# A change to a kernel

A Trainium2 kernel in raw Bass. Each change is traced through the code before it is run; then its result is given, and at the end why.

## The inputs

From the reference program:

~~~python
D_MODEL = 1024
BATCH = 1
SEQ = 1024
DEPTH = 1
GRID_W = 64
CTX_LEN = 256
EPS = 1e-6
CONV_CH = 256
CONV_WIDTH = 31
GDN_HEADS = 4
GDN_DK = 64
GDN_DV = 64
GDN_WIDTH = GDN_HEADS * GDN_DV
GDN_QKV = 2 * GDN_HEADS * GDN_DK + GDN_WIDTH
SHORT_CONV = 5
GDN_CHUNK = 64
HEAD_DIM = 64
ATTN_Q_HEADS = 8
ATTN_KV_HEADS = 2
ATTN_GROUP = ATTN_Q_HEADS // ATTN_KV_HEADS
ATTN_WIDTH = ATTN_Q_HEADS * HEAD_DIM
Q_BLOCK = 128
ROPE_THETA = 10000.0
MIX_WIDTH = CONV_CH + GDN_WIDTH + ATTN_WIDTH
N_GROUPS = 4
EXPERTS_PER_GROUP = 8
N_EXPERTS = N_GROUPS * EXPERTS_PER_GROUP
TOP_K = 2
D_EXPERT = 512
MOE_BLOCK = 128
IN_SIZES = (GDN_QKV, 2 * GDN_HEADS, 2 * GDN_HEADS,
            ATTN_KV_HEADS * HEAD_DIM, ATTN_KV_HEADS * HEAD_DIM,
            CONV_CH, CONV_CH, GDN_WIDTH, ATTN_WIDTH)
CTX_STATE_COLS = GDN_QKV + 4 * GDN_HEADS + 2 * ATTN_KV_HEADS * HEAD_DIM
D_IN = CTX_STATE_COLS + 2 * CONV_CH + GDN_WIDTH + ATTN_WIDTH
kernel_name = "hybrid_conv_deltanet_gqa_hmoe_dit"
~~~

The reference program's inputs, by name, type and shape:

~~~text
x: float32 [1, 1024, 1024]
c: float32 [1, 1024]
ctx: float32 [1, 256, 1024]
c_ctx: float32 [1024]
mod_w: float32 [1, 1024, 6144]
mod_b: float32 [1, 6144]
norm1_g: float32 [1, 1024]
norm2_g: float32 [1, 1024]
w_in: float32 [1, 1024, 2320]
conv_dw_w: float32 [1, 31, 256]
conv_dw_b: float32 [1, 256]
conv_ln_g: float32 [1, 256]
conv_ln_b: float32 [1, 256]
conv_pw_w: float32 [1, 256, 256]
conv_pw_b: float32 [1, 256]
gdn_conv_w: float32 [1, 5, 768]
gdn_a_log: float32 [1, 2, 4]
gdn_dt_bias: float32 [1, 2, 4]
gdn_norm_g: float32 [1, 64]
attn_q_norm_g: float32 [1, 64]
attn_k_norm_g: float32 [1, 64]
w_out: float32 [1, 1024, 1024]
router_group_w: float32 [1, 1024, 4]
router_group_b: float32 [1, 4]
router_expert_w: float32 [1, 1024, 32]
router_expert_b: float32 [1, 32]
expert_w_gate: float32 [1, 32, 1024, 512]
expert_w_up: float32 [1, 32, 1024, 512]
expert_w_down: float32 [1, 32, 512, 1024]
final_norm_g: float32 [1024]
~~~

## The kernel

This version passes the check below. Parts that the changes do not touch are left out, as marked.

~~~python
from contextlib import ExitStack
import concourse.bass as bass
from concourse import mybir
F32 = mybir.dt.float32
F32R = mybir.dt.float32r
I32 = mybir.dt.int32
U32 = mybir.dt.uint32
ALU = mybir.AluOpType
ACT = mybir.ActivationFunctionType
AX = mybir.AxisListType
P = 128
D = 1024
KT = D // P
L, LC = 1024, 256
NT, NCT = L // P, LC // P
TA = NT + NCT
TOK = L + LC
EPS = 1e-6
NH, HD = 4, 64
# ... lines 20 to 45 left out
    same = p // 64 == f // 64
    earlier = p < f
# ... lines 48 to 53 left out
    row = np.repeat(np.arange(L // 64), 64).astype(np.float32)
# ... lines 55 to 66 left out
def trunk(nc, x, c, ctx_in, c_ctx, mod_w, mod_b, norm1_g, norm2_g, w_in,
# ... lines 68 to 72 left out
    with ctx:
# ... lines 74 to 85 left out
        psum = ctx.enter_context(nc.psum_tensor("psum", [P, 8, 512], F32))
        def at(kb, *dims, dt=F32):
            n = 1
            for d in dims:
                n *= d
            o = int(kb * 256)
            v = arena[:, o:o + n] if o < CUT else small[:, o - CUT:o - CUT + n]
            if dt != F32:
                v = v.bitcast(dt)
            if len(dims) == 2:
                v = v.rearrange("p (a b) -> p a b", a=dims[0])
            elif len(dims) == 3:
                v = v.rearrange("p (a b c) -> p a b c", a=dims[0], b=dims[1])
            elif len(dims) == 4:
                v = v.rearrange("p (a b c d) -> p a b c d", a=dims[0], b=dims[1], c=dims[2])
            return v
# ... lines 102 to 179 left out
        s2_kt, s2_ktv, s2_ktl, s2_zo, s2_zk, s2_zero, s2_idr = (
            sem("s2_" + n) for n in ("kt", "ktv", "ktl", "zo", "zk", "zero", "idr"))
# ... lines 182 to 220 left out
        def evac_jobs(eng, me, n0, n1):
            for n in range(n0, n1):
# ... lines 223 to 228 left out
                if kind == "xT":
                    a0, na = GROUPS[i]
                    dst, src = hT[:, j, a0 * P:(a0 + na) * P], b[:, 0:na * P]
                    if e == "A":
                        nc.scalar.activation(dst, src, ACT.Copy).then_inc(done, 1)
# ... lines 234 to 250 left out
                elif kind == "kv":
                    nc.scalar.activation(ab[:, i, :], b[:, 0:16], ACT.Copy)
# ... lines 253 to 261 left out
                if e == "A":
                    nc.scalar.activation(dst, src, ACT.Copy).then_inc(done, 1)
# ... lines 264 to 333 left out
        def queries(act, n):
# ... lines 335 to 337 left out
            nc.scalar.activation(qT2[n % 4], psum[:, MISC, :], ACT.Copy).then_inc(s2_qt, 1)
# ... lines 339 to 363 left out
        def row_out(act, n):
# ... lines 365 to 367 left out
            nc.scalar.activation(qTm[n % 4], psum[:, MISC, :], ACT.Copy).then_inc(s2_rowv, 1)
# ... lines 369 to 371 left out
        def _(sp):
# ... lines 373 to 387 left out
            def x_in(a):
                src = ctx_in[0, a * P:(a + 1) * P, :] if a < NCT else x[0, (a - NCT) * P:(a - NCT + 1) * P, :]
# ... lines 390 to 471 left out
        def _(act):
# ... lines 473 to 494 left out
            for j in range(2, 4):
                last = nc.scalar.activation(modrow[0:2, j * 512:(j + 1) * 512], psum[32 * j:32 * j + 2, 0, :], ACT.Copy)
# ... lines 497 to 509 left out
            nc.scalar.activation(idr, ident, ACT.Copy).then_inc(s2_idr, 1)
            act.wait_ge(s_ssk, 1)
            nc.scalar.activation(ssh[:, 64:84], ssh[:, 64:84], ACT.Sqrt, bias=eps_h[:, 0:1], scale=1.0 / HD).then_inc(s_stdk, 1)
            def keys_out(g0):
                for g in range(g0, g0 + 3):
# ... lines 515 to 517 left out
                    nc.scalar.activation(kTh[:, v, o:o + w], psum[:, g % 3, 0:w], ACT.Copy).then_inc(s2_ktv, 1)
# ... lines 519 to 543 left out
        def _(dve):
# ... lines 545 to 652 left out
            nc.vector.tensor_copy(kn[:, 0:NCT], ksrc[:, 0:NCT])
            for t in range(NT):
                sn = ropet[:, t, 64:128].rearrange("p (a b c) -> p a b c", a=2, b=2)
                for hf in range(2):
                    nc.vector.tensor_tensor(rotated(ktmp[:, t])[:, :, :, hf, :], rotated(ksrc[:, NCT + t])[:, :, :, 1 - hf, :],
                                            sn[:, :, hf, :].unsqueeze(1).broadcast_to([P, KVH, 2, 16]), ALU.mult)
                last = nc.vector.tensor_tensor(kn[:, NCT + t], ksrc[:, NCT + t],
                                               ropet[:, t, 0:64].unsqueeze(1).broadcast_to([P, KVH, HD]), ALU.mult)
            link(last)
            link(nc.vector.tensor_tensor(kn[:, NCT:], kn[:, NCT:], ktmp[:, 0:NT], ALU.add))
# ... lines 663 to 693 left out
        def _(pe):
# ... lines 695 to 748 left out
            for n, (kind, i, j, e) in enumerate(jobs):
                if kind != "xT":
# ... lines 751 to 761 left out
                    for k in range(KT):
# ... lines 763 to 777 left out
                        else:
                            c0, m = (0, 256) if kind == "z" else (256, 512)
                            a = NCT + i
# ... lines 781 to 804 left out
                if n in (J_Q + 2, J_Q + 3):
# ... lines 806 to 808 left out
                    for g in range(3 * (n - J_Q - 2), 3 * (n - J_Q - 2) + 3):
# ... lines 810 to 812 left out
                        for i_ in range(KCH[ch][1] // P):
                            for r in (slice(0, 64), slice(64, 128)):
# ... lines 815 to 862 left out
        def _(dve):
# ... lines 864 to 873 left out
            def inverse(p, half_):
# ... lines 875 to 878 left out
                c_ = slice(256 * half_, 256 * half_ + 256)
# ... lines 880 to 903 left out
        def _(act):
# ... lines 905 to 915 left out
            def raw_out(p):
                hh, m = divmod(p, QH // 2)
                act.wait_ge(s2_pv, KTL * (p + 1))
                nc.scalar.activation(attnT[:, m, hh * 512:(hh + 1) * 512], psum[:, 7, :], ACT.Copy).then_inc(s2_ev, 1)
# ... lines 920 to 944 left out
        def _(pe):
            def scores(p, j, b):
# ... lines 947 to 953 left out
                keys = slice(j * P, (j + 1) * P)
# ... lines 955 to 981 left out
                for k in range(2):
                    last = nc.tensor.matmul(psum[:, MISC, :], wpw[:, k, m * P:(m + 1) * P],
                                            cacc[:, k, hh * 512:(hh + 1) * 512], start=k == 0, stop=k == 1)
                last.then_inc(s2_pwm, 1)
            def for_next(p, i):
                scores_for_max(pe, heads_of(p + 1)[i // 4], i % 4)
            pe.wait_ge(s2_pw, 16)
            for p in range(PAIRS):
                more = p + 1 < PAIRS
                for jj in range(KTL // 2):
                    scores(p, 2 * jj, 0)
                    scores(p, 2 * jj + 1, 0)
                    if more:
                        if jj == 0:
                            turn(pe, heads_of(p + 1)[0])
                        else:
                            for_next(p, (0, 2, 4, 7)[jj - 1])
                    scores(p, 2 * jj, 1)
                    scores(p, 2 * jj + 1, 1)
                    if p and jj == 1:
                        denominators(p - 1)
                    if more and jj == 3:
                        for_next(p, 5)
                    if p < 4 and jj == 4:
                        pointwise(p)
                    if jj:
                        values(p, 2 * jj - 2)
                        values(p, 2 * jj - 1)
                    elif p:
                        values(p - 1, KTL - 2)
                        values(p - 1, KTL - 1)
                    if more:
                        if jj == 0:
                            turn(pe, heads_of(p + 1)[1])
                        elif jj < 4:
                            for_next(p, (1, 3, 6)[jj - 1])
                        if jj == 3:
                            if p:
                                pe.wait_ge(s2_rec, 2 * p)
                            max_row(pe, 2 * p + 2)
                        if jj == 4:
                            if p < 4:
                                pe.wait_ge(s2_out, p + 1)
                            max_row(pe, 2 * p + 3)
            values(PAIRS - 1, KTL - 2)
            values(PAIRS - 1, KTL - 1)
            denominators(PAIRS - 1)
        middle.close()
        retire_semaphores()
        tok = at(41, TA, 3, NH, HD)
        u_all = at(71, TA, 2, NH, HD)
        wT_all = at(91, TA, NH, P)
        qgT_all = at(115, NT, NH, P)
        pT_all = at(0, NT, 2, NH * HD)
        zs = at(141, NT, 256)
        XT_all, Ln_all, X_all = at(71, TA, 8, HD), at(91, TA, 8, HD), at(111, TA, 8, HD)
        m_inc, m_low, m_16 = at(16, 2, HD), at(16.5, HD), at(16.75, HD)
        sqt = at(131, 2, 512)
        gU, decay = (at(131, 2, NH, HD), at(171, 2, NH, HD)), at(133, 2, 8, HD)
        kb, tmp = at(149, 8, HD), at(151, 1024)
        kqT, kbT = at(155, 2, 4, P), at(159, 2, 4, P)
        dlow, dinc = at(163, 2, 8, HD), at(167, 2, 8, HD)
        M_, WT_ = at(171, 2, 8, HD), at(175, 2, 8, HD)
        kvb = at(179, 2, NH, P)
        qg = at(183, NH, 2, HD)
        sysL = at(185, TA // 2, 16, 16)
        sysX, sysXT = (at(179, 4, 16, 16), at(138, 1, 16, 16)), (at(175, 4, 16, 16), at(137, 1, 16, 16))
        m_pre = at(187, 2, P)
        onesf, m_same = at(140, P), at(140.5, P)
        arow, dtrow = at(193, 8), at(193.03125, 8)
        gnr = at(193.0625, HD)
        AB = TA * 16
        o = 194.75
        gx, gy, gz = at(o + .625, TA, 2, NH), at(o + .9375, TA, 2, NH), at(o + 1.25, TA, 2, NH)
        beta, bexp = at(o + 1.5625, TA, 2, NH), at(o + 1.875, TA, 2, NH)
        gam, egam, ekd = at(o + 2.1875, TA, 2, NH), at(o + 2.5, TA, 2, NH), at(o + 2.8125, TA, 2, NH)
        glb = at(o + 3.125, 2, TA, NH)
        ssn = at(o + 3.4375, TA * 8)
        oss = at(o + 4.0625, NT * NH)
        e2 = at(o + 4.1875, 2)
# ... lines 1062 to 1068 stand in the diff
        gdnT = at(57, 2, L)
        low_h = nc.dram_tensor("low_blocks", (TA, P, 512), F32)
        inv_h = nc.dram_tensor("inverse_blocks", (2, 8, TA, 8 * 256), F32)
        low_dram, inv_dram = low_h.ap(), inv_h.ap()
        EARLY_K = (0, 1, 4, 5, 6, 7)
        early_mix = [convT[:, 0], convT[:, 1]] + [attnT[:, k] for k in range(4)]
        early_w = ([at(kb, 512) for kb in (201, 203, 205, 190.5, 127, 129)],
                   [at(kb, 512) for kb in (155, 157, 159, 161, 149, 163)])
        EARLY1 = 5
        EARLY = [(t, 0) for t in range(NT)] + [(t, 1) for t in range(EARLY1)]
        NE0 = 5
        NEK = len(EARLY_K)
        EARLY_BANK = (6, 7, 7, 7, 7, 0, 1, 6, 7, 0, 1, 6, 7)
        early_dram = nc.dram_tensor("early_out", (2, L, 512), F32).ap()
        def early_y(e):
            return at(123 + 2 * (e % 2), 512) if e < NE0 else at((167, 133)[e % 2], 512)
        def early_rows_of(e):
            t, hh = EARLY[e]
            return early_dram[hh, t * P:(t + 1) * P, :]
        third = ExitStack()
        b3 = third.enter_context(nc.Block())
        def sems(names):
            return (sem("s3_" + n) for n in names.split())
        s3_cst, s3_row, s3_one, s3_unit, s3_clear = sems("cst row one unit clear")
        s3_tr, s3_tra, s3_trd = sems("tr tra trd")
        s3_v, s3_a = sems("v a")
        s3_x, s3_sig, s3_abs, s3_g, s3_sq, s3_ssn, s3_stdn, s3_norm = sems("x sig abs g sq ssn stdn norm")
        s3_pre, s3_prev, s3_gl, s3_eg = sems("pre prev gl eg")
        s3_kb, s3_kq, s3_kqv, s3_gU, s3_gb, s3_E, s3_abd, s3_D = sems("kb kq kqv gU gb E abd D")
        s3_dlow, s3_dinc, s3_G, s3_Q, s3_L, s3_PT = sems("dlow dinc G Q L PT")
        s3_low = [sem("s3_low0"), sem("s3_low1")]
        s3_sys, s3_base, s3_back, s3_inv = ([sem(f"s3_{n}{g}") for g in range(2)] for n in ("sys", "base", "back", "inv"))
        s3_M, s3_WT, s3_WTv, s3_RT, s3_RX, s3_XT, s3_X = sems("M WT WTv RT RX XT X")
        s3_R32, s3_T0, s3_T1 = sems("R32 T0 T1")
        s3_ew0, s3_ew1, s3_ep, s3_ey = sems("ew0 ew1 ep ey")
        s3_esp, s3_est = ([sem(f"s3_{n}{i}") for i in range(2)] for n in ("esp", "est"))
        s3_kvb, s3_qg, s3_qgt, s3_w, s3_u, s3_wv, s3_uv, s3_qgv = sems("kvb qg qgt w u wv uv qgv")
        SLOTS = ((0, 4), (4, 1))
        LAST_TILE = (8, TA)
        def lat(t):
            return t >= NCT
        def group(t):
            return 0 if t < LAST_TILE[0] else 1
        def half(c_):
            return slice(64 * c_, 64 * c_ + 64)
        def heads(v):
            return v.unsqueeze(2).broadcast_to([v.shape[0], NH, HD])
        def wide(v):
            return v.rearrange("p d h -> p (d h)").unsqueeze(2).broadcast_to([P, 8, HD])
        def both(v):
            return v.unsqueeze(1).broadcast_to([P, 2, NH, HD])
        def parity(v, hp):
            return v.rearrange("p (d a b) n -> p d a b n", d=2, b=2)[:, :, :, hp, :]
        def bank(b):
            return psum[:, b, :].rearrange("p (a n) -> p a n", n=HD)
        def inverse_back(eng, g, n):
            s0, ns = SLOTS[g]
            for s in range(ns):
                for half_ in range(2):
                    t = 2 * (s0 + s) + half_
                    eng.dma_start(inv_dram[n, :, t], (sysXT, sysX)[n][g][64 * half_:64 * half_ + 64, s]).then_inc(s3_back[g], 16)
        def inverse_in(eng, g, n):
            s0, ns = SLOTS[g]
            v = (XT_all, X_all)[n]
            for m in range(8):
                rows = bass.AP(inv_h, ((n * 8 + m) * TA + 2 * s0) * 8 * 256, [[16, 16], [256, 16 * ns], [1, 16]])
                j = m % 4 * 16
                eng.dma_start(v[16 * m:16 * m + 16, 2 * s0:2 * s0 + 2 * ns, :, j:j + 16].rearrange("p t a j -> p (t a) j"),
                              rows).then_inc(s3_inv[g], 16)
        @b3.sync
        def _(sp):
            sp.dma_start(arow, drow(gdn_a_log)).then_inc(s3_row, 16)
            sp.dma_start(dtrow, drow(gdn_dt_bias)).then_inc(s3_row, 16)
            sp.dma_start(gnr, drow(gdn_norm_g)).then_inc(s3_row, 16)
            for w, k in zip(early_w[0], EARLY_K):
                sp.dma_start(w, w_out[0, k * P:(k + 1) * P, 0:512]).then_inc(s3_ew0, 16)
            sp.dma_start(m_pre, cst[:, M_PRE * P:(M_PRE + 2) * P].rearrange("p (a n) -> p a n", a=2)).then_inc(s3_cst, 16)
            sp.dma_start(m_same, cst[:, M_SAME * P:(M_SAME + 1) * P]).then_inc(s3_cst, 16)
            sp.dma_start(at(16, 4 * HD), cst[:, M_NARROW:M_NARROW + 4 * HD]).then_inc(s3_cst, 16)
            def collect(t):
# ... lines 1149 to 1187 left out
        def _(pool):
# ... lines 1189 to 1205 left out
            def masked_decay(t):
# ... lines 1207 to 1211 left out
                if lat(t):
                    if lat(t - 2):
                        pool.wait_ge(s3_PT, t - 1 - NCT)
# ... lines 1215 to 1238 left out
            def products(t):
# ... lines 1240 to 1247 left out
                if lat(t):
                    if t > NCT:
                        pool.wait_ge(s3_qgt, t - NCT)
# ... lines 1251 to 1276 left out
        def _(act):
# ... lines 1278 to 1281 left out
            def tokens(t):
                act.wait_ge(s3_tr, 2 * t + 1)
                nc.scalar.activation(tok[:, t, 0:2].rearrange("p a h d -> p (a h d)"), psum[:, 2 * t % 4, :], ACT.Copy
# ... lines 1285 to 1302 left out
            def transposed(t):
                act.wait_ge(s3_kq, t + 1)
                if t >= 2:
                    act.wait_ge(s3_G, t - 1)
                    if lat(t - 2):
                        act.wait_ge(s3_Q, t - 1 - NCT)
                na = 4 if lat(t) else 2
                nc.scalar.activation(kqT[:, t % 2, 0:na], psum[:, 0, 0:na * P].rearrange("p (a n) -> p a n", a=na), ACT.Copy)
                nc.scalar.activation(kbT[:, t % 2], psum[:, 1, :].rearrange("p (a n) -> p a n", a=4), ACT.Copy
# ... lines 1312 to 1317 left out
            def early_sums(e):
# ... lines 1319 to 1322 left out
                nc.scalar.activation(early_y(e), psum[:, EARLY_BANK[e], :], ACT.Copy).then_inc(s3_ey, 1)
# ... lines 1324 to 1336 left out
            for t in range(1, TA):
# ... lines 1338 to 1341 left out
                if t <= 5:
                    zeros = ident[:, 0:HD].unsqueeze(1).unsqueeze(1).broadcast_to([P, 2, 8, HD])
                    nc.scalar.activation(XT_all[:, 2 * t - 2:2 * t], zeros, ACT.Copy, scale=0.0).then_inc(s3_clear, 1)
# ... lines 1345 to 1363 left out
            def merged(t, level):
                act.wait_ge(s3_WT, 2 * t + 1 + level)
                for c_ in range(2):
                    last = nc.scalar.activation(WT_[half(c_), t % 2], bank(4 * (t % 2) + c_)[half(c_)], ACT.Copy)
                last.then_inc(s3_WTv, 1)
            def corner(t):
                act.wait_ge(s3_R32, t + 1)
                for c_ in range(2):
                    r = slice(64 * c_ + 32, 64 * c_ + 64)
                    last = nc.scalar.activation(X_all[r, t, 4:8, 0:32], bank(4 * (t % 2) + 2 + c_)[r, 4:8, 0:32], ACT.Copy)
                last.then_inc(s3_T1, 1)
            def outputs(t):
                act.wait_ge(s3_w, t + 1)
                if lat(t):
                    act.wait_ge(s3_qgt, t + 1 - NCT)
                b0 = 4 * (t % 2)
                for c_ in range(2):
                    last = nc.scalar.activation(wT_all[:, t, :, half(c_)], bank(b0 + c_)[:, 0:4], ACT.Copy)
                last.then_inc(s3_wv, 1)
                if lat(t):
                    act.wait_ge(s3_u, t + 1)
                    for i in range(2):
                        last = nc.scalar.activation(qgT_all[:, t - NCT, 2 * i:2 * i + 2],
                                                    psum[:, b0 + i, 256:512].rearrange("p (h n) -> p h n", h=2), ACT.Copy)
# ... lines 1388 to 1396 left out
        def _(dve):
# ... lines 1398 to 1441 left out
            def spans(t):
                dve.wait_ge(s3_gb, t + 1)
                if t >= 2:
                    dve.wait_ge(s3_dlow, t - 1)
                    if lat(t - 2):
                        dve.wait_ge(s3_dinc, t - 1 - NCT)
# ... lines 1448 to 1460 left out
            def scores(t):
                dve.wait_ge(s3_Q, t + 1 - NCT)
                dve.wait_ge(s3_dinc, t + 1 - NCT)
                for hp in range(2):
                    last = nc.vector.tensor_tensor(
                        parity(pT_all[:, t - NCT].rearrange("p d (h n) -> p (d h) n", n=HD), hp),
# ... lines 1467 to 1514 left out
            def corner(t):
                dve.wait_ge(s3_R32, t + 1)
                for c_ in range(2):
                    r = slice(64 * c_, 64 * c_ + 32)
# ... lines 1519 to 1535 left out
        def _(pe):
# ... lines 1537 to 1610 left out
            def gram(t):
# ... lines 1612 to 1627 left out
                if t == NCT:
                    pe.wait_ge(s3_gl, 4)
                    pe.wait_ge(s3_prev, 2)
                else:
                    pe.wait_ge(s3_PT, t - NCT)
# ... lines 1633 to 1660 left out
            def first(t):
# ... lines 1662 to 1667 left out
                if t == 1:
                    pe.wait_ge(s3_ey, len(EARLY))
                    pe.wait_ge(s3_PT, NT)
                    pe.wait_ge(s3_E, TA)
                if t >= 2:
                    pe.wait_ge(s3_wv, t - 1)
                    if lat(t - 2):
                        pe.wait_ge(s3_qgv, t - 1 - NCT)
                blocks(b0, t, M_[:, t % 2], XT_all[:, t]).then_inc(s3_WT, 1)
            def second(t):
                b0 = 4 * (t % 2)
                pe.wait_ge(s3_WTv, 2 * t + 1)
                if t >= 2:
                    pe.wait_ge(s3_uv, t - 1)
                blocks(b0, t, X_all[:, t], WT_[:, t % 2]).then_inc(s3_RT, 1)
                blocks(b0 + 2, t, WT_[:, t % 2], X_all[:, t]).then_inc(s3_RX, 1)
            def third_(t):
                pe.wait_ge(s3_XT, t + 1)
                blocks(4 * (t % 2), t, Ln_all[:, t], XT_all[:, t]).then_inc(s3_WT, 1)
            def fourth_(t):
                b0 = 4 * (t % 2)
                pe.wait_ge(s3_WTv, 2 * t + 2)
                pe.wait_ge(s3_X, t + 1)
                blocks(b0 + 2, t, X_all[:, t], WT_[:, t % 2], range(4))
                blocks(b0 + 2, t, WT_[:, t % 2], X_all[:, t], range(4, 8)).then_inc(s3_R32, 1)
            def outputs(t):
                b0 = 4 * (t % 2)
                pe.wait_ge(s3_T0, t + 1)
                pe.wait_ge(s3_T1, t + 1)
                pe.wait_ge(s3_kvb, t + 1)
                def inverse_t(d, h, r):
                    return XT_all[r, t, h] if d == 0 else X_all[r, t, 4 + h]
                for d in range(2):
                    for h in range(NH):
                        for c_ in range(2):
                            r = half(c_)
                            last = nc.tensor.matmul(psum[half(d), b0 + c_, h * HD:(h + 1) * HD], kvb[r, d, h, 0:64],
                                                    inverse_t(d, h, r), start=True, stop=True)
                last.then_inc(s3_w, 1)
                if lat(t):
                    pe.wait_ge(s3_qg, t + 1 - NCT)
                    for h in range(NH):
                        o = 256 + h % 2 * P
                        last = nc.tensor.transpose(psum[:, b0 + h // 2, o:o + P], qg[:, h].rearrange("p d n -> p (d n)"), ident)
                    last.then_inc(s3_qgt, 1)
                for d in range(2):
                    for h in range(NH):
                        for c_ in range(2):
                            r = half(c_)
                            a = 4 * d + h
                            last = nc.tensor.matmul(psum[r, b0 + 2 + c_, a * HD:(a + 1) * HD], inverse_t(d, h, r),
                                                    kvb[r, d, h, 64:128], start=True, stop=True)
                last.then_inc(s3_u, 1)
            first(0)
            second(0)
            for t in range(TA):
                third_(t)
                if t + 1 < TA:
                    first(t + 1)
                fourth_(t)
                if t + 1 < TA:
                    second(t + 1)
                outputs(t)
        third.close()
        retire_semaphores()
        STEPS = 2 * TA
        wo_kb = (133, 137, 149, 153, 173, 177, 181, 189)
        wo = [at(kb, D) for kb in wo_kb]
        x1 = at(65, NT, D)
        gate1 = at(97, D)
        xr = at(101, NT, D)
        early_in = at(157, NT, 512), at(0, EARLY1, 512)
        ORDER4 = [(t, 1) for t in range(EARLY1, NT)] + [(t, 1) for t in range(EARLY1)] + [(t, 0) for t in range(NT)]
        BOTH4 = [max(ORDER4.index((t, hh)) for hh in range(2)) + 1 for t in range(NT)]
        def chunk_of(i, d):
            g = i if d == 0 else (3 - i if i < 4 else 23 - i)
            return g // 2, g % 2
        xn = [at(4 * t if t < 4 else 25 + 4 * t, D) for t in range(NT)]
        fourth = ExitStack()
        b4 = fourth.enter_context(nc.Block())
# ... lines 1748 to 1755 stand in the diff
        def _(sp):
            for k in range(KT):
                sp.dma_start(wo[k], w_out[0, k * P:(k + 1) * P, :]).then_inc(s4_wo, 16)
            sp.wait_ge(s4_o, 2 * 16)
            sp.wait_ge(s4_S, 2 * STEPS)
            sp.dma_start(early_in[1], early_dram[1, 0:EARLY1 * P].rearrange("(t p) n -> p t n", p=P)).then_inc(s4_early1, 16)
            sp.dma_start(gate1, drow(gate_dram[0:1, :])).then_inc(s4_g1, 16)
            sp.dma_start(xr, x.rearrange("a (t p) n -> p (a t) n", p=P)).then_inc(s4_x, 16)
            sp.wait_ge(s4_v, 1)
            sp.dma_start(early_in[0], early_dram[0].rearrange("(t p) n -> p t n", p=P)).then_inc(s4_early0, 16)
        @b4.gpsimd
        def _(pool):
            nc.gpsimd.memset(S_, 0.0).then_inc(s4_zero, 1)
            for i in range(STEPS):
                for d in range(2):
                    t, c_ = chunk_of(i, d)
                    r = slice(64 * c_, 64 * c_ + 64)
                    rd = slice(64 * d, 64 * d + 64)
                    n = 2 * i + d
                    if n:
                        pool.wait_ge(s4_kd, n)
                    if i >= 2:
                        pool.wait_ge(s4_up, 2 * (i - 2) + d + 1)
                        if d == 0:
                            pool.wait_ge(s4_up, 2 * (i - 2) + 2)
                    nc.gpsimd.tensor_tensor(kd[r, i % 2], tok[r, t, 1], heads(ekd[r, t, d]), ALU.mult).then_inc(s4_kd, 1)
                if i:
                    pool.wait_ge(s4_S, 2 * i)
                else:
                    pool.wait_ge(s4_zero, 1)
                pool.wait_ge(s4_kd, 2 * i + 2)
                for d in range(2):
                    t, c_ = chunk_of(i, d)
                    rd = slice(64 * d, 64 * d + 64)
                    if d:
                        pool.wait_ge(s4_Sg, 2 * i + 1)
                    nc.gpsimd.tensor_tensor(Sg[rd], S_[rd, i % 2], heads(glb[rd, c_, t]), ALU.mult).then_inc(s4_Sg, 1)
        @b4.scalar
        def _(act):
            for i in range(4, STEPS):
                for d in range(2):
# ... lines 1797 to 1807 stand in the diff
                m, hh = divmod(n, 2)
                act.wait_ge(s4_yt, n + 1)
                nc.scalar.activation(gdnT[:, m, hh * 512:(hh + 1) * 512], psum[:, n, :], ACT.Copy).then_inc(s4_yv, 1)
            for t in range(NT):
                act.wait_ge(s4_res, BOTH4[t])
                if t:
                    act.wait_ge(s4_ssq, t)
                nc.scalar.activation(psum[:, 0:2, :].rearrange("p a n -> p (a n)"), x1[:, t], ACT.Square,
                                     accum_out=ssq[:, t:t + 1]).then_inc(s4_ssq, 1)
                act.wait_ge(s4_ssq, t + 1)
                nc.scalar.activation(rstd[:, t:t + 1], ssq[:, t:t + 1], ACT.Sqrt, bias=epst, scale=1.0 / D
                                     ).then_inc(s4_rms, 1)
        @b4.vector
        def _(dve):
            link = [0]
            def chain(ins):
                link[0] += 1
                bump(dve, s4_v, ins, link[0])
            for i in range(STEPS):
                for d in range(2):
                    t, c_ = chunk_of(i, d)
                    r = slice(64 * c_, 64 * c_ + 64)
                    dve.wait_ge(s4_wS, 2 * i + d + 1)
                    if i >= 2 and d == 0:
                        dve.wait_ge(s4_up, 2 * i - 2)
                        if i >= 6:
                            dve.wait_ge(s4_o2, 2 * (i - 6) + 2)
                    nc.vector.tensor_tensor(vn[r, i % 2], u_all[r, t, d],
                                            psum[r, d, 0:256].rearrange("p (h n) -> p h n", h=NH), ALU.subtract
                                            ).then_inc(s4_vn, 1)
                for d in range(2):
                    t, c_ = chunk_of(i, d)
                    rd = slice(64 * d, 64 * d + 64)
                    dve.wait_ge(s4_up, 2 * i + d + 1)
                    dve.wait_ge(s4_Sg, 2 * i + d + 1)
                    if i >= 1 and d == 0:
                        dve.wait_ge(s4_Sg, 2 * i)
                        if i >= 5:
                            dve.wait_ge(s4_o1, 2 * (i - 5) + 2)
# ... lines 1847 to 1861 stand in the diff
            chain(nc.vector.tensor_tensor(osq, otok, otok, ALU.mult))
            nc.vector.tensor_reduce(oss, osq.rearrange("p t h n -> p (t h) n"), AX.X, ALU.add).then_inc(s4_oss, 1)
            dve.wait_ge(s4_std, 1)
            chain(nc.vector.reciprocal(oss, oss))
            ov = otok.rearrange("p t h n -> p (t h) n")
            chain(nc.vector.tensor_tensor(ov, ov, oss.unsqueeze(2).broadcast_to([P, NT * NH, HD]), ALU.mult))
            chain(nc.vector.tensor_tensor(ov, ov, gnr.unsqueeze(1).broadcast_to([P, NT * NH, HD]), ALU.mult))
            nc.vector.tensor_tensor(of, of, zs, ALU.mult).then_inc(s4_y, 1)
            dve.wait_ge(s4_g1, 16)
            dve.wait_ge(s4_x, 16)
            def normalise(t):
                dve.wait_ge(s4_rms, t + 1)
                nc.vector.reciprocal(rstd[:, t:t + 1], rstd[:, t:t + 1]).then_inc(s4_rrms, 1)
                dve.wait_ge(s4_rrms, t + 1)
                if t == 4:
                    dve.wait_ge(s4_yt, 4)
                nc.vector.tensor_scalar(xn[t], x1[:, t], rstd[:, t:t + 1], None, ALU.mult).then_inc(s4_xn, 1)
            for n, (t, hh) in enumerate(ORDER4):
                cols = slice(hh * 512, (hh + 1) * 512)
                dve.wait_ge(s4_mm, n + 1)
                nc.vector.tensor_tensor(x1[:, t, cols], psum[:, 4 + n % 4, :], gate1[:, cols], ALU.mult).then_inc(s4_ev, 1)
                dve.wait_ge(s4_ev, n + 1)
                nc.vector.tensor_tensor(x1[:, t, cols], x1[:, t, cols], xr[:, t, cols], ALU.add).then_inc(s4_res, 1)
                if t and n + 1 == BOTH4[t]:
                    normalise(t - 1)
            normalise(NT - 1)
        @b4.tensor
        def _(pe):
            pe.wait_ge(s4_zero, 1)
            for i in range(STEPS):
                for d in range(2):
                    t, c_ = chunk_of(i, d)
                    r, rd = slice(64 * c_, 64 * c_ + 64), slice(64 * d, 64 * d + 64)
                    if i:
                        pe.wait_ge(s4_S, 2 * (i - 1) + d + 1)
                        pe.wait_ge(s4_vn, 2 * (i - 1) + d + 1)
                    for h in range(NH):
                        last = nc.tensor.matmul(psum[r, d, h * HD:(h + 1) * HD], wT_all[rd, t, h, r], S_[rd, i % 2, h],
                                                start=True, stop=True)
                    last.then_inc(s4_wS, 1)
                if i >= 4:
# ... lines 1903 to 1913 stand in the diff
                    r, rd = slice(64 * c_, 64 * c_ + 64), slice(64 * d, 64 * d + 64)
                    pe.wait_ge(s4_kd, 2 * i + d + 1)
                    pe.wait_ge(s4_vn, 2 * i + d + 1)
                    if i:
                        pe.wait_ge(s4_S, 2 * i)
                    for h in range(NH):
                        last = nc.tensor.matmul(psum[rd, 2 + c_, h * HD:(h + 1) * HD], kd[r, i % 2, h], vn[r, i % 2, h],
                                                start=True, stop=True)
                    last.then_inc(s4_up, 1)
                if i >= 4:
# ... lines 1924 to 1935 stand in the diff
            def sums(n):
                t, hh = ORDER4[n]
                if hh and t >= EARLY1:
                    project(n, early_k)
                else:
                    if hh:
                        pe.wait_ge(s4_early1, 16)
                    else:
                        pe.wait_ge(s4_early0, 16)
                    nc.tensor.matmul(psum[:, 4 + n % 4, :], ident, early_in[hh][:, t], start=True, stop=False)
            def project(n, ks):
                t, hh = ORDER4[n]
                for k in ks:
                    last = nc.tensor.matmul(psum[:, 4 + n % 4, :], mix[k][:, t * P:(t + 1) * P],
                                            wo[k][:, hh * 512:(hh + 1) * 512], start=k == 0, stop=k == late_k[-1])
                return last
            pe.wait_ge(s4_wo, 16 * KT)
            pe.wait_ge(s4_o, 2 * 16)
            for n in range(4):
                sums(n)
            pe.wait_ge(s4_y, 1)
            for n in range(4):
                m, hh = divmod(n, 2)
                for t in range(4):
                    last = nc.tensor.transpose(psum[:, n, t * P:(t + 1) * P],
                                               otok[:, hh * 4 + t, 2 * m:2 * m + 2].rearrange("p h n -> p (h n)"), ident)
                last.then_inc(s4_yt, 1)
            pe.wait_ge(s4_yv, 4)
            for n in range(2 * NT):
                if n >= 4:
                    pe.wait_ge(s4_ev, n - 3)
                    sums(n)
                project(n, late_k).then_inc(s4_mm, 1)
        fourth.close()
        retire_semaphores()
        STEPS6 = [BLOCKS6[b] for b in ORDER6]
        NS = len(STEPS6)
        LOOP_ROW = LOOP_BLOCK * P
        assert sorted(ORDER6) + [LOOP_BLOCK] == list(range(len(BLOCKS6)))
        owner6, final6 = {}, {}
        for s in range(NS):
            for h, (_, _, r) in enumerate(STEPS6[s]):
                owner6.setdefault(r, (s, h))
                final6[r] = s
        loop_rank = BLOCKS6[LOOP_BLOCK][0][2]
        def first_row(s):
            return ORDER6[s] * P
        h2T = at(101, 2, KT, 512)
        wr = at(97, KT, NG + NE)
        lgT = at(98.5, 2, 512)
        lg = at(162, NT, NG + NE)
        gpad, gmax = at(164, NT, 8), at(164.25, NT, 8)
        gidx, gidf = at(164.5, NT, 8, dt=U32), at(164.75, NT, 1)
        gexp, gsum = at(165, NT, NG), at(165.25, NT)
        inG, le = at(166, NT, NE), at(167, NT, NE)
        m1, i1 = at(168, NT, 8), at(168.25, NT, 8, dt=U32)
        m2, i2 = at(168.5, NT, 8), at(168.75, NT, 8, dt=U32)
        sel1, sel2, selS = at(169, NT, NE), at(170, NT, NE), at(171, NT, NE)
        before = at(172, NE, NT + 1)
        chosen, go_on = at(57, NE, NT + 1), at(58.5, NE, NT + 1)
        pos, late = at(174, NT, NE), at(175, NT, NE)
        more = at(176, NE, 8)
        cnt, key, over, nbs, bend, bst, zer = (at(177 + .125 * i, NE) for i in range(7))
        base_cap, diff, ranked = at(178, 2, NE), at(178.25, NE), at(178.375, NE)
        base, cap = base_cap[:, 0], base_cap[:, 1]
        gt, gt2, onehot = (at(179 + .125 * i, NE) for i in range(3))
        keyc, rkc, exf = at(179.5, 1), at(179.53125, 1), at(179.625, NE + 1)
        ended = at(57, NE, NE)
        blkf = at(184, NE)
        slf1, slf2 = at(184.75, NT), at(184.875, NT)
        e_row, g_row, j_row, b_row = at(186, NE), at(186.25, NE), at(186.5, 8), at(186.75, NE)
        rev_row, rev_col, e_col = at(187, NE), at(187.25, 1), at(187.3125, 1)
        rbias = at(188, NG + NE)
        early, ones5 = at(190, P), at(190.5, P)
        places = at(180, 2, P)
        i1f, i2f, e2, wsum = at(191.5, NT, 1), at(191.625, NT, 1), at(191.75, NT), at(191.875, NT)
        w1, w2 = at(202.5, NT), at(202.625, NT)
        slot1, slot2 = at(202.75, NT, dt=I32), at(202.875, NT, dt=I32)
        exs, loop_e, loop_n = at(203, NE, dt=I32), at(203.25, NE + 1, dt=I32), at(203.5, 1, dt=I32)
        NB = NX
# ... lines 2016 to 2113 left out
        def _(act):
# ... lines 2115 to 2121 left out
            nc.scalar.activation(lgT[0:NG + NE, 0], psum[0:NG + NE, 4, :], ACT.Copy).then_inc(s5_lta, 1)
# ... lines 2123 to 2127 left out
            nc.scalar.activation(table, psum[:, 4, 0:NB], ACT.Copy).then_inc(s5_table, 1)
            nc.scalar.activation(wtab, psum[:, 4, NB:2 * NB], ACT.Copy)
            nc.scalar.activation(loop_w[:, 1:], psum[:, 4, 2 * NB - NL:2 * NB], ACT.Copy)
            b = NB + first_row(NS - 1) // P
            nc.scalar.activation(loop_w[:, 0:1], psum[:, 4, b:b + 1], ACT.Copy).then_inc(s5_table, 1)
# ... lines 2133 to 2252 left out
        def _(pe):
# ... lines 2254 to 2273 left out
            for hh, copied in enumerate((s5_lta, s5_ltd)):
                pe.wait_ge(copied, 1)
                r = slice(64 * hh, 64 * hh + ne)
# ... lines 2277 to 2398 left out
        def _(act):
# ... lines 2400 to 2408 left out
            def hidden(s):
                act.wait_ge(s6_H, s + 1)
                nc.scalar.activation(hT, psum[:, 6, :].rearrange("p (k n) -> p k n", k=FT), ACT.Copy).then_inc(s6_hT, 1)
# ... lines 2412 to 2505 left out
        def _(pe):
# ... lines 2507 to 2533 left out
            def gate(s):
# ... lines 2535 to 2538 left out
                product(0, xT, landed("G", s), KT, slice(0, FE)).then_inc(s6_G, 1)
            def up(s):
                if not isinstance(s, int) or s:
                    pe.wait_ge(s6_h, s)
                product(1, xT, landed("U", s), KT, slice(0, FE)).then_inc(s6_U, 1)
            def down(s, ws=None):
# ... lines 2545 to 2548 left out
                for hh in range(2):
                    last = product(4 + hh, hT, ws, FT, slice(512 * hh, 512 * hh + 512))
# ... lines 2551 to 2558 left out
            def step(s, before_):
                gate(s)
                up(s)
# ... lines 2562 to 2574 left out
            def residual(t, rows, first, last_):
                for hh in range(2):
                    c = slice(512 * hh, 512 * hh + 512)
# ... lines 2578 to 2611 left out
~~~

## The check

Each version is built for the chip and then run in the instruction-level simulator with its race detector on. The run must end, and the outputs must be finite and agree with the reference within bounds. A version can fail by a data race, a semaphore race, a deadlock, NaN or inf, wrong values, a read of memory that it has not written, or a refusal by the build. The simulator fills memory that was never written with NaN and refuses most reads of bytes that still belong to an earlier tile. The race detector takes semaphore waits and drains, with what follows from them, as order. Queue order serves between TensorE's matmuls and transposes, except in the row-tile case below; on another engine it does not order a compute instruction's write after an earlier compute instruction's read, whatever the distance. It also counts as data races, when nothing orders them, two engines on one PSUM bank and 32-partition quadrant, reads included; two matmuls from different row tiles of one tiling mode into one bank and quadrant; and two Pool instructions in which different Q7 cores both read or both write the same 16 partitions, the cores being counted from each operand's start partition. A wait on an engine's compute instruction covers its earlier compute instructions. Most reads of SBUF or PSUM bytes last written under another tensor's name are refused, padding included.

## Change 1, to the kernel above

~~~diff
--- before.py
+++ after.py
@@ -1062,7 +1062,6 @@
         S_ = at(111, 2, NH, HD)
         Sg = at(113, NH, HD)
         vn, kd = at(131, 2, NH, HD), at(185, 2, NH, HD)
-        o1s = at(187, 2, NH, HD)
         o_f = at(157, 2, NT, NH * HD)
         otok = at(41, NT, NH, HD)
         osq = at(49, NT, NH, HD)
@@ -1748,8 +1747,8 @@
         def sems4(names):
             return (sem("s4_" + n) for n in names.split())
         s4_wo, s4_x, s4_g1 = sems4("wo x g1")
-        s4_zero, s4_kd, s4_wS, s4_vn, s4_up, s4_S, s4_Sg, s4_o1, s4_o1c, s4_o2, s4_o = sems4(
-            "zero kd wS vn up S Sg o1 o1c o2 o")
+        s4_zero, s4_kd, s4_wS, s4_vn, s4_up, s4_S, s4_Sg, s4_o1, s4_o2, s4_o = sems4(
+            "zero kd wS vn up S Sg o1 o2 o")
         s4_v, s4_oss, s4_std, s4_y, s4_yt, s4_yv, s4_mm, s4_ev, s4_res = sems4("v oss std y yt yv mm ev res")
         s4_ssq, s4_rms, s4_rrms, s4_xn, s4_early0, s4_early1 = sems4("ssq rms rrms xn early0 early1")
         @b4.sync
@@ -1797,11 +1796,8 @@
                     t, c_ = chunk_of(i, d)
                     r = slice(64 * c_, 64 * c_ + 64)
                     n = 2 * (i - 4) + d
-                    act.wait_ge(s4_o1, n + 1)
-                    if n >= 4:
-                        act.wait_ge(s4_o, n - 2 if d == 0 else n - 3)
-                    nc.scalar.activation(o1s[r, i % 2].rearrange("p h n -> p (h n)"), psum[r, 4 + d, 0:256], ACT.Copy
-                                         ).then_inc(s4_o1c, 1)
+                    act.wait_ge(s4_o2, n + 1)
+                    nc.scalar.activation(o_f[r, d, t - NCT], psum[r, 4 + 2 * (i % 2) + d, 0:256], ACT.Copy).then_inc(s4_o, 1)
             act.wait_ge(s4_oss, 1)
             nc.scalar.activation(oss, oss, ACT.Sqrt, bias=epst, scale=1.0 / HD).then_inc(s4_std, 1)
             for n in range(4):
@@ -1847,15 +1843,6 @@
                     nc.vector.tensor_tensor(S_[rd, (i + 1) % 2], Sg[rd],
                                             psum[rd, 2 + c_, 0:256].rearrange("p (h n) -> p h n", h=NH), ALU.add
                                             ).then_inc(s4_S, 1)
-                if i >= 4:
-                    for d in range(2):
-                        t, c_ = chunk_of(i, d)
-                        r = slice(64 * c_, 64 * c_ + 64)
-                        n = 2 * (i - 4) + d
-                        dve.wait_ge(s4_o1c, n + 1)
-                        dve.wait_ge(s4_o2, n + 1)
-                        nc.vector.tensor_tensor(o_f[r, d, t - NCT], o1s[r, i % 2].rearrange("p h n -> p (h n)"),
-                                                psum[r, 6 + c_, 0:256], ALU.add).then_inc(s4_o, 1)
             dve.wait_ge(s4_o, 2 * 16)
             of = otok.rearrange("p t h n -> p t (h n)")
             chain(nc.vector.tensor_tensor(of, o_f[:, 0], o_f[:, 1], ALU.add))
@@ -1903,11 +1890,11 @@
                     for d in range(2):
                         t, c_ = chunk_of(i, d)
                         r, rd = slice(64 * c_, 64 * c_ + 64), slice(64 * d, 64 * d + 64)
-                        if i >= 5:
-                            pe.wait_ge(s4_o1c, 2 * (i - 5) + d + 1)
+                        if i >= 6:
+                            pe.wait_ge(s4_o, 2 * (i - 6) + d + 1)
                         for h in range(NH):
-                            last = nc.tensor.matmul(psum[r, 4 + d, h * HD:(h + 1) * HD], qgT_all[rd, t - NCT, h, r],
-                                                    S_[rd, i % 2, h], start=True, stop=True)
+                            last = nc.tensor.matmul(psum[r, 4 + 2 * (i % 2) + d, h * HD:(h + 1) * HD], qgT_all[rd, t - NCT, h, r],
+                                                    S_[rd, i % 2, h], start=h == 0, stop=False)
                         last.then_inc(s4_o1, 1)
                 for d in range(2):
                     t, c_ = chunk_of(i, d)
@@ -1924,12 +1911,11 @@
                     for d in range(2):
                         t, c_ = chunk_of(i, d)
                         r = slice(64 * c_, 64 * c_ + 64)
-                        if i >= 5:
-                            pe.wait_ge(s4_o, 2 * (i - 5) + 2)
+                        pe.wait_ge(s4_o1, 2 * (i - 4) + d + 1)
                         for h in range(NH):
-                            last = nc.tensor.matmul(psum[r, 6 + c_, h * HD:(h + 1) * HD],
+                            last = nc.tensor.matmul(psum[r, 4 + 2 * (i % 2) + d, h * HD:(h + 1) * HD],
                                                     pT_all[r, t - NCT, d, h * HD:(h + 1) * HD], vn[r, i % 2, h],
-                                                    start=True, stop=True)
+                                                    start=False, stop=h == NH - 1)
                         last.then_inc(s4_o2, 1)
             mix = [convT[:, 0], convT[:, 1], gdnT[:, 0], gdnT[:, 1]] + [attnT[:, k] for k in range(4)]
             early_k, late_k = EARLY_K, (2, 3)
~~~

### Trace

1. Hunks in order.
- `o1s` (187–189) loses its name.
- `s4_o1c` goes; `s4_o` stays.
- Scalar: the copy into `o1s` becomes a copy of `psum[r, 4 + 2 * (i % 2) + d, 0:256]` into `o_f`, waiting `s4_o2` and incrementing `s4_o`.
- Vector: the add into `o_f`, with its waits on `s4_o1c` and `s4_o2`, is removed.
- Tensor, first product: bank `4+d` becomes `4+2(i%2)+d`, the wait becomes `s4_o` at `2(i-6)+d+1` from i=6, and flags are `start=h == 0, stop=False`.
- Tensor, second product: bank `6+c_` becomes the same bank as the first product, the wait becomes `s4_o1`, and flags are `start=False, stop=h == NH - 1`.

2. Indices. STEPS=20. i=4: d=0 gives g=4, t=2, c_=0; d=1 gives g=19, t=9, c_=1. i=5: d=0 gives t=2, c_=1; d=1 gives g=18, t=9, c_=0. i=12: g=12 and 11, so t=6, c_=0 and t=5, c_=1. i=19: g=19 and 4, so t=9, c_=1 and t=2, c_=0. `t - NCT` stays in 0..7. For each d the sixteen steps cover each (t, half) once, so all of `o_f` is written, once, before it is read.

3. Do the start flags keep the four head columns right? For i=4, d=0 the output is partitions 0–63 of bank 4. The h=0 matmul starts a group. By the Trainium skill's page on PSUM it clears the written bits of the whole 2 KiB bank on the quadrants written, here 0 and 1, and overwrites columns 0–63. Heads 1, 2 and 3 have `start=False` and find clear bits at columns 64–255, so they overwrite and set them. The second product finds all 256 columns set and adds. Its sum is q·S plus P·vn, which is what the removed add formed. A start on every head would have cleared earlier heads' bits; `start=h == 0` avoids that.

4. Can another start hit the same bank and quadrants between the two products? Step i uses banks 4+2(i%2) for d=0 and the next one for d=1. Between them the queue holds only the `up` products, in banks 2 and 3. Nothing else starts in banks 4–7 inside the loop. Step i+1 uses the other pair. Stale bits left by the preceding block are cleared by the h=0 matmul at i=4 and i=5, on exactly the quadrants then used, and likewise at each later reuse.

5. Row tiles. The first product contracts over `rd`, so its row tile is d; the second contracts over `r`, so its row tile is c_. At i=4 these agree. At i=5, d=0 they differ: rows 0–63, then rows 64–127, both into bank 6, partitions 64–127. Queue order does not serve across row tiles. The line `pe.wait_ge(s4_o1, 2 * (i - 4) + d + 1)` waits for 3 at i=5, d=0. Increments 1 and 2 came from i=4, and 3 comes from this very product's last head. At i=5, d=1 it waits for 4. At i=19, d=1 it waits for 32, the last increment. The four heads of each product share one row tile and disjoint columns, so queue order is enough there.

6. Could the d=1 increment of `s4_o1` satisfy the d=0 wait? All increments come from matmuls on one queue, and the skill's TensorE page says matmuls start and complete in program order. Count 3 is therefore the d=0 product at i=5. The same holds for the Scalar wait on `s4_o2`.

7. Bank reuse. Step 6, d=0 writes bank 4, last used at step 4, d=0. It waits `s4_o` ≥ 1, which is the Scalar copy n=0, of (4,0). d=1 waits 2, the copy of (4,1) from bank 5. At i=12, d=0 the wait is 13: n=12 is (10,0), bank 4. At i=19, d=1 it is 28: n=27 is (17,1), bank 7. At i=5, banks 6 and 7 have not been used in this block. The copy itself waited for the second product, so the new start is also ordered after the old cross-tile write.

8. Is any PSUM bank touched by Scalar and Tensor at once? Scalar reads (i,d) only after `s4_o2` reaches n+1. While it reads bank 4, Tensor may write bank 5, banks 6 and 7, or banks 0–3. Bank 4 is held back by step 7's wait. Vector now touches only banks 0–3 in the loop. After the loop `sums` writes banks 4–7, behind `pe.wait_ge(s4_o, 2 * 16)`, the last Scalar copy.

9. Deadlock question. The second product's wait is met by matmuls ahead of it on the same queue. Step i's first product waits for the copy of i-2, which needs only the second product of i-2, already issued. Scalar waits for nothing else in that loop. Vector at i waits `s4_o2` 2(i-6)+2 and `s4_o1` 2(i-5)+2, both from earlier Tensor steps. No cycle appears.

10. What did the removed Vector waits protect? `vn[r, i % 2]` is overwritten at step i while the second product of i-2 may read it; `dve.wait_ge(s4_o2, 2 * (i - 6) + 2)` stands, at i=6 asking 2. `S_[rd, (i + 1) % 2]` is overwritten after the first product of i-1; `s4_o1` at 2(i-5)+2 stands, at i=5 asking 2. Neither relied on the removed block.

11. `o_f` bytes. 2·8·256 floats are 16 KiB, 157–173. `wo` occupies 153–157 and 173–177, so there is no overlap. `early_in[0]` reuses 157–173, but its load waits `s4_v` 1. That increment belongs to the first chained add, which reads both halves of `o_f` after `dve.wait_ge(s4_o, 2 * 16)`. Scalar's 32 writes lie before that, so ordering holds from the new writer as well.

12. Other loads after `s4_o` 32 include `early_in[1]` over `pT_all` at 0–10, `gate1` at 97–101 over `wT_all`, and `xr` at 101–133 over `qgT_all` and `vn`. The final Scalar increment follows `s4_o2` 32, which covers all Tensor reads before it, the `qgT_all` reads included. `s4_S` 40 covers `up` and `Sg`.

13. Legality. Scalar reads fp32 PSUM [64,256] starting at partition 0 or 64 and writes fp32 SBUF at the same partitions. Tensor output of 64 columns stays inside one bank. No printed line still names `o1s` or `s4_o1c`.

14. Weighing. No fault found. The riskiest new access is the second product at odd i, accumulating from another row tile into the bank just written; the `s4_o1` wait closes it. The bit handling across heads closes at `start=h == 0`. What remains is a possible objection in the check to groups opened at one head and closed at another; the flags as the Trainium skill gives them make `last_mm` inert. The forecast is a pass.

Verdict before the run: it passes the check (chance of passing: 92 in 100).

### Result

The version passed the check. It also gave the right result on a Trainium2 chip.

## Why change 1 passed

A near version failed with a data race:

~~~text
PsumBankConflict: PSUM bank conflict (core 0): PE WRITE(psum) and the earlier PE WRITE(psum) both use PSUM bank 6, partitions 64-95, and nothing orders them: the earlier instruction is PE instruction #3230 and engine PE is only synchronized with PE instructions through #3226. PSUM collision: two Tensor Engine matmuls from different row tiles (stationary operands at SBUF partitions 0 and 64, tiling mode 64x64) write the same PSUM bank quadrant (partitions 64-127 and 64-127) without ordering. The PE array runs different row tiles of one tiling mode concurrently; on trn2 this is NRT error 1004 (PSUM_COLLISION) at 4 or more fp32 columns per matmul and silently wrong sums at 1-2 columns.
[cut]
~~~

From that version to this one:

~~~diff
--- before.py
+++ after.py
@@ -1912,4 +1912,5 @@
                         t, c_ = chunk_of(i, d)
                         r = slice(64 * c_, 64 * c_ + 64)
+                        pe.wait_ge(s4_o1, 2 * (i - 4) + d + 1)
                         for h in range(NH):
                             last = nc.tensor.matmul(psum[r, 4 + 2 * (i % 2) + d, h * HD:(h + 1) * HD],
~~~

The place most easily broken is the second product at odd `i`. The first product's stationary operand is `qgT_all[rd, ...]`, row tile d. The second's is `pT_all[r, ...]`, row tile c_. At even `i` from 4 on, c_ equals d. At odd `i` they differ. Before the change each bank had one row tile: `4 + d` took tile d and `6 + c_` took tile c_. Now both products write `4 + 2 * (i % 2) + d`.

The near version differs only by lacking `pe.wait_ge(s4_o1, 2 * (i - 4) + d + 1)`. Its message gives bank 6, partitions 64-127, stationary operands at SBUF partitions 0 and 64. That fits odd `i`, d=0, c_=1, likely first at i=5. There the wait asks 3, the increment on the first product's last head, so the first product is complete before the second writes. The rule is in the message and the PSUM page: different row tiles of one tiling mode may not write one bank and quadrant unordered.

The sum itself holds because `start=h == 0` clears the bank's bits once on the written quadrants, heads 1 to 3 overwrite, and the second product, all `start=False`, adds. Before the bank pair is reused, `pe.wait_ge(s4_o, 2 * (i - 6) + d + 1)` waits for the copy of step i-2.

The trace in hindsight. The forecast was right. Step 5 decided it: it took i=5, d=0, bank 6, partitions 64–127, tiles 0 and 64, and the count 3. The near version's message names the same bank, partitions and tiles; it prints neither the step nor the count. Step 4 is false in "the queue holds only the `up` products": for d=0 the d=1 first product, with its own start, also lies between, and for d=1 the d=0 second product does. They write the neighbouring bank (5 or 7 for d=1, 4 or 6 for d=0), so its conclusion stands. The other numbers recount correctly. Step 14's doubt about a group opened at one head and closed at another is settled: the version passed the check, and the chip gave the right result.

To carry over. When two matmul products are merged into one PSUM accumulation, compare the start partitions of their stationary operands for each loop parity; where the row tiles differ and the tiling mode is the same, look for a wait that covers the first product's last matmul, or an explicit drain, before the second writes the same bank and quadrant.
